# A change to a kernel

A Trainium2 kernel in raw Bass. Each change is traced through the code before it is run; then its result is given, and at the end why.

## The inputs

From the reference program:

~~~python
D_MODEL = 2048
BATCH = 1
SEQ = 256
DEPTH = 2
N_MEM = 256
EPS = 1e-6
N_EVEN = (DEPTH + 1) // 2
N_ODD = DEPTH // 2
SB_HEADS = 4
SB_HEAD_DIM = 256
SB_WIDTH = SB_HEADS * SB_HEAD_DIM
SB_BLOCK = 128
SB_MASK_VALUE = -1e4
POOL_WINDOWS = (2, 4, 8, 16)
POOL_GROUPS = len(POOL_WINDOWS)
POOL_WIDTH = D_MODEL - SB_WIDTH
POOL_GROUP_DIM = POOL_WIDTH // POOL_GROUPS
EVEN_IN = 3 * SB_WIDTH + POOL_WIDTH
GLA_HEADS = 4
GLA_KEY_DIM = D_MODEL // 2
GLA_VAL_DIM = D_MODEL
GLA_HK = GLA_KEY_DIM // GLA_HEADS
GLA_HV = GLA_VAL_DIM // GLA_HEADS
GLA_GATE_RANK = 16
GLA_GATE_NORMALIZER = 16.0
GLA_CHUNK = 64
ODD_IN = 2 * GLA_KEY_DIM + 2 * GLA_VAL_DIM + GLA_GATE_RANK
X_HEADS = 4
X_HEAD_DIM = D_MODEL // X_HEADS
D_FF = -(-8 * D_MODEL // (3 * 256)) * 256
kernel_name = "stickbreak_pool_gla_hybrid_trunk"
F32 = jnp.float32
_drawn_inputs = setup_inputs
def setup_inputs(seed: int = 0) -> dict:
    key = jax.random.key(seed)
    ks = jax.random.split(key, 20)
    def nrm(k, shape, fan_in):
        return jax.random.normal(k, shape, F32) * (fan_in ** -0.5)
    D = D_MODEL
    return {
        "x": jax.random.normal(ks[0], (BATCH, SEQ, D), F32),
        "mem": jax.random.normal(ks[1], (BATCH, N_MEM, D), F32),
        "norms": 1.0 + 0.1 * jax.random.normal(ks[2], (DEPTH, 6, D), F32),
        "mem_norm": 1.0 + 0.1 * jax.random.normal(ks[3], (D,), F32),
        "even_w_in": nrm(ks[4], (N_EVEN, D, EVEN_IN), D),
        "pool_w": nrm(ks[5], (N_EVEN, POOL_GROUPS, POOL_GROUP_DIM, POOL_GROUP_DIM), POOL_GROUP_DIM),
        "pool_scale": 1.0 + 0.1 * jax.random.normal(ks[6], (N_EVEN, POOL_WIDTH), F32),
        "even_w_out": nrm(ks[7], (N_EVEN, D, D), D),
        "odd_w_in": nrm(ks[8], (N_ODD, D, ODD_IN), D),
        "gla_gate_w": nrm(ks[9], (N_ODD, GLA_GATE_RANK, GLA_KEY_DIM), GLA_GATE_RANK),
        "gla_gate_b": 0.1 * jax.random.normal(ks[10], (N_ODD, GLA_KEY_DIM), F32),
        "gla_gnorm": 1.0 + 0.1 * jax.random.normal(ks[11], (N_ODD, GLA_HV), F32),
        "odd_w_out": nrm(ks[12], (N_ODD, GLA_VAL_DIM, D), GLA_VAL_DIM),
        "xattn_wq": nrm(ks[13], (DEPTH, D, D), D),
        "xattn_wk": nrm(ks[14], (DEPTH, D, D), D),
        "xattn_wv": nrm(ks[15], (DEPTH, D, D), D),
        "xattn_wo": nrm(ks[16], (DEPTH, D, D), D),
        "ffn_w_gate": nrm(ks[17], (DEPTH, D, D_FF), D),
        "ffn_w_up": nrm(ks[18], (DEPTH, D, D_FF), D),
        "ffn_w_down": nrm(ks[19], (DEPTH, D_FF, D), D_FF),
    }
def setup_inputs(seed=0):
    import zlib
    import numpy as np
    out = dict(_drawn_inputs(seed))
    spreads = {}
    factors = {}
    for name, (base, spread) in spreads.items():
        noise = np.random.default_rng([zlib.crc32(name.encode()), seed]).standard_normal(out[name].shape)
        drawn = base * np.exp(spread * noise) if base else spread * noise
        out[name] = __import__('jax').numpy.asarray(drawn.astype(out[name].dtype))
    for name, factor in factors.items():
        out[name] = (out[name] * factor).astype(out[name].dtype)
    return out
~~~

## The kernel

This version passes the check below. Parts that the changes do not touch are left out, as marked.

~~~python
from collections import namedtuple
from contextlib import ExitStack
import concourse.bass as bass
from concourse import mybir
F32 = mybir.dt.float32
F32R = mybir.dt.float32r
ALU = mybir.AluOpType
ACT = mybir.ActivationFunctionType
AX_X = mybir.AxisListType.X
P = 128
NB = 512
EPS = 1e-6
MASKED = -1e4
CHUNK = 2048
W_SLOTS = 4
HALF = CHUNK // 2
WIDE = 5
WORK = 4
SUMMED = 11
B11, B12, B22, B21 = 0, 1, 2, 3
Strip = namedtuple("Strip", "c n g a u")
def build(nc, x, mem, norms, mem_norm, even_w_in, pool_w, pool_scale, even_w_out, odd_w_in, gate_w,
          gate_b, gnorm, odd_w_out, wq, wk, wv, wo, w_gate, w_up, w_down, out):
    T, D = x.shape
    MT = T // P
    KT = D // P
    FF = w_gate.shape[2]
    FT = FF // P
    LAYERS = norms.shape[0]
# ... lines 30 to 34 left out
    XH, XD = 4, D // 4
    assert (T, D, MT, KT, LAYERS) == (256, 2048, 2, 16, 2) and FF % NB == 0
    plan = {}
# ... lines 38 to 43 left out
        before = 4 * g - sum(1 for k in loaded_sums if k < g)
# ... lines 45 to 137 left out
    def set_count(l, i, s):
        return SET_ROUNDS * l + 1 + SETS * i + SET_ORDER.index(s) + 1
    def added_by(name, i):
        return 2 * (ADDED.index(name) + i + 1)
    SPILLS = ["x_out0", "gu0", "gla_qk", "x_out1", "gu1"]
    RELOADS = ["x_out0", "gu0", "gla_qk", "mix_out1", "x_out1", "gu1"]
    def kept_count(name):
        return 32 * (SPILLS.index(name) + 1)
    def back_count(name):
        return 16 * (RELOADS.index(name) + 1)
    def turn_counts(name, i):
        pl, k = (plan["gla_qk_end"], 0) if name == "gla_qk" and i else (plan[name], i)
        return pl["r"] + k, pl["rf"] + k
    def roots_until(pre):
        return 2 if pre == "mem_norm" else 4 + 4 * (TURNS.index(pre) + 1)
    def strip_of(name, i=0):
        return plan[name]["strips"][i]
    def sums_used(name, i):
        return strip_of(name, i).c + 6 + W_SLOTS
    def cut(w, s):
        return w.rearrange("(s k p) n -> s p k n", s=4, p=P)[s]
    with ExitStack() as ctx:
        cursor = [(nc.sbuf_base + 31) // 32 * 32]
        def place(name, shape, dt, offset):
            return nc.alloc_sbuf_tensor_at(name, [P] + shape, dt, offset=offset)
# ... lines 163 to 169 left out
        def sem(name):
            return ctx.enter_context(nc.semaphore(name))
        KB = 1024
        wide = [sb(f"wide{k}", [CHUNK]) for k in range(WIDE)]
        w_hi = sb("w_hi", [W_SLOTS, CHUNK], F32R)
        w_sum = place("w_sum", [W_SLOTS, CHUNK], F32, cursor[0])
# ... lines 176 to 182 stand in the diff
        area = cursor[0]
        cursor[0] += 56 * KB
# ... lines 185 to 201 left out
        xg = place("xg", [MT, D], F32, area + 16 * KB)
# ... lines 203 to 211 stand in the diff
        sp_t = place("sp_t", [SBH, 384], F32, area + 38 * KB)
# ... lines 213 to 252 left out
        part = sb("part", [MT])
# ... lines 254 to 269 left out
        ps = ctx.enter_context(nc.psum_tensor("ps", [P, 8, NB], F32))
        kv_dram = nc.dram_tensor("kv_scratch", (LAYERS, 2, P, KT * T), F32, kind="Internal").ap()
        x_dram = nc.dram_tensor("x_scratch", (P, MT * D), F32, kind="Internal").ap()
# ... lines 273 to 282 left out
        x_kept = sem("x_kept")
        x_back = sem("x_back")
        hi_done = sem("hi_done")
        lo_done = sem("lo_done")
        w_used = sem("w_used")
        m0_done = sem("m0_done")
        bank_free = [sem(f"bank_free{i}") for i in range(8)]
        work_full = [None] * WORK + [sem(f"work_full{i}") for i in range(WORK, 8)]
# ... lines 291 to 294 left out
        pv_done = sem("pv_done")
# ... lines 296 to 302 stand in the diff
        pw_in = sem("pw_in")
# ... lines 304 to 360 left out
        hi_ev_at, n_ev = {}, 0
        for name, banks in ([("mem_norm", 8), ("pre_mix0", 8), ("sb_pv", 4), ("pool_map", 8), ("pre_x0", 8),
                             ("x_pv0", 8), ("pre_ff0", 8), ("pre_mix1", 8), ("gla_t", 8), ("pre_x1", 8),
                             ("x_pv1", 8), ("pre_ff1", 8)]):
# ... lines 365 to 419 left out
                    strips("gla_qk", odd_w_in)
                    strips("gla_v", odd_w_in, 2 * GH * GK)
                    strips("gla_r", odd_w_in, 2 * GH * GK + GH * GV)
                    strips("mix_out1", odd_w_out)
# ... lines 424 to 441 left out
        def _(pool):
# ... lines 443 to 467 left out
            def spill_x(xs):
                for m in range(MT):
                    pool.wait_ge(x_done, xs - 1 + m)
                    pool.dma_start(x_dram[:, m * D:(m + 1) * D], xres[:, m, :]).then_inc(x_kept, 16)
            def reload_x(kept, used):
                pool.wait_ge(x_kept, kept_count(kept))
                pool.wait_ge(w_used, used)
                pool.dma_start(xres[:].rearrange("p m n -> p (m n)"), x_dram).then_inc(x_back, 16)
# ... lines 476 to 487 left out
            load_gain(norms[0, 0])
# ... lines 489 to 496 stand in the diff
            for t in range((2 << 3) - 1):
# ... lines 498 to 522 left out
            for l in range(LAYERS):
                if l == 0:
                    load_pre_gain(norms[0, 2])
                    pool.wait_ge(w_used, sums_used("sb_vu", 1))
                    pool.dma_start(xres[:], x.rearrange("(m p) n -> p m n", p=P)).then_inc(x_again, 16)
                    pool.wait_ge(bank_free[7], plan["pool_map"]["r"] + 2)
                    load_gain(norms[0, 1])
                else:
# ... lines 531 to 535 left out
                    for t, q0 in ((0, 0), (1, P)):
                        part = gla_sc[:, :, t, q0:T]
# ... lines 538 to 543 left out
                    pool.wait_ge(gnorm_used, 1)
                    load_gain(norms[1, 1])
# ... lines 546 to 553 stand in the diff
                else:
                    pool.wait_ge(w_used, sums_used("mix_out0", 1))
# ... lines 556 to 565 stand in the diff
                reload_x(f"x_out{l}", sums_used(f"x_out{l}", 1))
                turn_roots()
                spill_x(2 * (3 * l + 2))
                for st in plan[f"gu{l}"]["strips"][1:]:
# ... lines 570 to 579 left out
                pool.wait_ge(w_used, strip_of(f"down{l}", 1).c + B_CHUNK + 6 + W_SLOTS)
# ... lines 581 to 596 left out
        def _(act):
# ... lines 598 to 608 left out
            def split_halves(st, s, halves=range(2)):
# ... lines 610 to 616 left out
                for h in halves:
                    if c == 0 and h:
                        landed(0)
                    part = slice(h * HALF, (h + 1) * HALF)
                    nc.scalar.activation(w_hi[:, c % W_SLOTS, part], src[:, part], ACT.Copy).then_inc(hi_done, 1)
            nothing = lambda: None
# ... lines 623 to 707 left out
            def round_transposes(name, m, chunks=(0,) * 4):
                pl = plan[name]
                for b in range(4):
                    if chunks[b]:
                        act.wait_ge(w_used, chunks[b] + W_SLOTS)
                    act.wait_ge(work_full[WORK + b], pl["rf"] + m + 1)
                    nc.scalar.activation(
                        act_hi[:, 4 * b:4 * b + 4, m * P:(m + 1) * P],
                        ps[:, WORK + b, :].rearrange("p (k t) -> p k t", t=P), ACT.Copy).then_inc(hi_ev, 1)
            def take_m0(st, q, dst, scale=None):
                def run():
                    act.wait_ge(m0_done, st.a + q + 1)
                    nc.scalar.activation(dst, ps[:, 2 * q, :], ACT.Copy, scale=by_token(scale, 0))\
                        .then_inc(bank_free[2 * q], 1)
                return run
            def take_both(st, q, reuse=(), scale=None):
                def run():
                    for m in range(MT):
                        if m == 0:
                            act.wait_ge(m0_done, st.a + q + 1)
                            for free in reuse:
                                act.wait_ge(*free)
                        else:
                            act.wait_ge(w_used, st.c + 4 * q + 4 + W_SLOTS)
                        nc.scalar.activation(nat[:, q, m, :], ps[:, 2 * q + m, :], ACT.Copy,
                                             scale=by_token(scale, m))\
# ... lines 734 to 740 stand in the diff
                        act.wait_ge(rstd_done, roots_until(pre))
                for i, st in enumerate(pl["strips"]):
# ... lines 743 to 748 stand in the diff
                                .then_inc(bank_free[b], 1)
                        return run
                    def reuse(q, i=i):
                        return ((work_full[WORK + 2 * q + 1], pl["rf"] + i),) if pl["rf"] + i else ()
# ... lines 753 to 811 left out
            def output(name, st_next, nxt):
                st, st1 = plan[name]["strips"]
                rest8(st)
                left_squares = lambda: (square_banks([(0, 0)], 0), square_banks([(1, 0)], 1))
                def take_right():
                    for m in range(MT):
                        if m == 0:
                            act.wait_ge(m0_done, st.a + 2)
                        else:
                            act.wait_ge(w_used, st.c + 8 + W_SLOTS)
                        cols, bank = slice(NB, 2 * NB), ps[:, 2 + m, :]
                        nc.scalar.activation(y[:, m, cols], bank, ACT.Copy)
                        nc.scalar.activation(hx[:, m, cols], bank, ACT.Square, accum_out=ssq_part[:, m, 1:2])                            .then_inc(bank_free[2 + m], 1)
                if st1.g is None:
                    lead(st1, left_squares, lambda: (square_banks([(2, 1)], 0), square_banks([(3, 1)], 1)))
                    rest8(st1, before_7=lambda: (square_banks([(0, 2)], 0), square_banks([(1, 2)], 1)))
                else:
                    lead(st1, left_squares, take_right, lambda: token_hi(name))
                    rest11(st1, y[:, 0, 3 * NB:], y[:, 1, 3 * NB:])
                return turn(st_next, last_quad(st1), nxt, st1.g is not None)
# ... lines 832 to 866 left out
            def x_square(m):
                def run():
                    act.wait_ge(x_in, 16)
                    square_x(m, y, hx)
                return run
            for l in range(LAYERS):
                if l:
                    act.wait_ge(kv_out[2 * l - 2], 16)
                mv = plan[f"mv{l}"]["strips"]
                if l == 0:
                    take_k = transposed("mk0", kx, mv[0], before_9=x_square(0),
                                        at_end=x_square(1), scale=rst_mem, pre="mem_norm")
                else:
                    take_k = transposed(f"mk{l}", kx, mv[0], scale=rst_mem, pre="mem_norm")
                def store_k():
                    pl = plan[f"mk{l}"]
                    for b in range(WORK, 8):
# ... lines 884 to 890 stand in the diff
                    round_transposes("pre_mix0", 0, (c + 7, c + 7, c + 10, c + 11))
                natural(mv[1], vx, 2 * NB, strip_of("mk1" if l == 0 else "sb_qk"), store_k, scale=rst_mem,
# ... lines 893 to 906 stand in the diff
                            nc.scalar.activation(zs[:, h, :], ps[:, WORK + h, 0:384], ACT.Copy, scale=SBD ** -0.5)\
# ... lines 908 to 922 left out
                    for b in (4, 6):
                        act.wait_ge(work_full[b], pl["rf"] + 1)
# ... lines 925 to 929 left out
                else:
                    def gate_rank():
                        act.wait_ge(gate_in, 16 * 4)
                        nc.scalar.activation(
                            gw_hi[:].rearrange("p k (r j) -> p k r j", j=RANK),
                            gw_raw[:].unsqueeze(2).broadcast_to([P, KT, 5, RANK]), ACT.Copy).then_inc(gw_done, 1)
# ... lines 936 to 943 left out
                    def gate_parts():
                        for t in range(8):
                            b, j = WORK + t // 2, t % 2
                            part = ps[:, b, j * T:(j + 1) * T]
# ... lines 948 to 959 left out
                    take_k = transposed("gla_qk", qk, v_strips[0], late, scale=rst, pre="pre_mix1", at_lead=gate_rank,
                                        before_8=root_row, before_9=rank_hi, at_end=gate_parts,
                                        behind_left=gate_logs)
# ... lines 963 to 1023 left out
                    split(nxt, 2)
                    silu_r(1, 1)
# ... lines 1026 to 1042 stand in the diff
                        nc.scalar.activation(px[:, h, m, :], ps[:, WORK + h, m * T:(m + 1) * T], ACT.Exp,
                                             bias=xmax[:, h, m:m + 1], scale=xs_scale[:, m:m + 1],
# ... lines 1045 to 1052 stand in the diff
                late = output(f"x_out{l}", strip_of(f"gu{l}"), f"pre_ff{l}")
                pl = plan[f"gu{l}"]
                gu = pl["strips"]
                def silu(i):
                    for m in range(MT):
                        if m == 0:
                            act.wait_ge(m0_done, gu[i].a + 1)
                        elif i == 0:
                            act.wait_ge(w_used, gu[i].c + 4 + W_SLOTS)
                        else:
                            act.wait_ge(w_used, gu[i].c + 9 + W_SLOTS)
                        if i < 2:
                            act.wait_ge(bank_free[2 + m], gu[i].u + 1)
# ... lines 1066 to 1069 left out
                def take_mid(i):
                    for b in range(WORK, 8):
                        act.wait_ge(work_full[b], pl["rf"] + i + 1)
                    nc.scalar.activation(mid[:, 4 * i:4 * i + 4, :], ps[:, WORK:8, 0:T], ACT.Copy)\
                        .then_inc(mid_taken, 1)
                rest8(gu[0], late, lambda: (act.wait_ge(rstd_done, roots_until(f"pre_ff{l}")), silu(0)))
                lead(gu[1], before_2=lambda: token_hi(f"gu{l}"))
                for i in range(1, STRIPS):
                    taken = l * 2 * (STRIPS - 1) + 2 * (i - 1)
                    rest11(gu[i], q_sb[:], p5_sb[:], ((prod_done, taken),) if taken else (),
                           before_9=lambda: take_mid(i - 1))
# ... lines 1081 to 1165 left out
        def _(dve):
# ... lines 1167 to 1303 left out
            def rest_transposes(name, m, banks=range(4)):
                e0 = hi_ev_at[name]
                for b in banks:
                    dve.wait_ge(hi_ev, e0 + 4 * m + b + 1)
# ... lines 1308 to 1311 left out
            def take_m1(st, q, dst, scale=None):
                def run():
                    dve.wait_ge(w_used, st.c + 4 * q + 4 + W_SLOTS)
                    src = ps[:, 2 * q + 1, :]
                    ins = nc.vector.tensor_copy(dst, src) if scale is None else \
# ... lines 1317 to 1329 stand in the diff
                                .then_inc(bank_free[b], 1)
                        return run
                    nx = pl["strips"][i + 1] if i == 0 else nxt
                    if st.g is None:
                        first_sums, other_sums = token_adds(name)
                        rest8(st, nothing, other_sums, lambda: (before_6(), first_sums()) if name == "gla_qk" else
                              (first_sums(), before_6()))
# ... lines 1337 to 1342 stand in the diff
                    before_5 = take_last if i else lambda: (take_last(), second())
                return before_5
            def natural(st, dst, col, nxt, before_5=nothing, before_7=nothing, before_1=nothing, at_end=nothing,
# ... lines 1346 to 1367 left out
            def x_update(m):
                nc.vector.scalar_tensor_tensor(out=xres[:, m, :], in0=y[:, m, :], scalar=rstd[:, m:m + 1],
                                               in1=xres[:, m, :], op0=ALU.mult, op1=ALU.add).then_inc(x_done, 1)
# ... lines 1371 to 1390 left out
            def turn(st, last, nxt, known=False, summed=False, x_ready=(), fresh=False, first_row_zero=False):
# ... lines 1392 to 1414 left out
                def late():
# ... lines 1416 to 1471 left out
            def output(name, st_next, nxt, x_ready, x_again_ready=(), first_row_zero=False):
                strips = plan[name]["strips"]
                first, second = strips
                def scale(i, q):
                    def run():
                        for m in range(MT):
                            if m == 0:
                                dve.wait_ge(m0_done, strips[i].a + q + 1)
                            else:
                                dve.wait_ge(w_used, strips[i].c + 4 * q + 4 + W_SLOTS)
                            scaled_h(2 * q + m, m, 2 * i + q)
                            scaled_y(2 * q + m, m, 2 * i + q).then_inc(y_scaled, 1)
# ... lines 1484 to 1517 left out
                lead(second, scale(0, 0), nothing, lambda: token_lo(name))
                rest11(second, before_7=scale_right, before_9=lambda: snaps_to_banks(second, y[:, 0, 3 * NB:], y[:, 1, 3 * NB:]))
                for m in range(MT):
# ... lines 1521 to 1528 stand in the diff
                        sl = slice(first_tile + 2 * k, first_tile + 2 * k + 2)
                        nc.vector.tensor_tensor(act_lo[:, sl, :], ps[:, b, :].rearrange("p (k t) -> p k t", t=T),
                                                act_hi[:, sl, :].bitcast(F32), ALU.subtract)\
                            .then_inc(bank_free[b], 1)
                    else:
                        for j in range(2):
                            t = 2 * k + j
                            dve.wait_ge(hi_ev, e0 + 2 * k + 2)
                            ins = nc.vector.scalar_tensor_tensor(
                                out=act_lo[:, first_tile + t, :], in0=ps[:, b, j * T:(j + 1) * T],
                                scalar=scale[:, t:t + 1], in1=act_hi[:, first_tile + t, :].bitcast(F32),
                                op0=ALU.mult, op1=ALU.subtract)
                        ins.then_inc(bank_free[b], 1)
            first = strip_of("mk0")
            dve.wait_ge(work_full[4], plan["vec"]["rf"] + 1)
# ... lines 1544 to 1546 left out
            def rest_mem(b, halves):
                e0 = hi_ev_at["mem_norm"]
                for j in range(2):
                    bank = WORK + 2 * (b % 2) + j
                    dve.wait_ge(hi_ev, e0 + 2 * b + j + 1)
# ... lines 1552 to 1564 left out
            def x_normed(m):
                def run():
                    if m == 0:
                        gain_ready()
                        root_ready()
                    normed(m, y, gain)
                return run
            for l in range(LAYERS):
                if l:
                    dve.wait_ge(kv_out[2 * l - 2], 16)
                mv = plan[f"mv{l}"]["strips"]
                take_k = transposed(f"mk{l}", kx, mv[0], scale=rst_mem)
# ... lines 1577 to 1583 stand in the diff
                        before_3=(lambda: rest_transposes("pre_mix0", 0)) if l else nothing)
            for l in range(LAYERS):
                if l == 0:
# ... lines 1587 to 1589 left out
                    def band_less_one():
                        dve.wait_ge(consts_done, 8)
                        for k in range(MT):
                            part = band[:, :, k, k * P:(k + 1) * P]
                            nc.vector.tensor_tensor(part, part, ident[:].unsqueeze(1).broadcast_to([P, 4, P]),
                                                    ALU.subtract).then_inc(band_done, 1)
# ... lines 1596 to 1600 left out
                    def log_weights():
                        for h in range(SBH):
                            dve.wait_ge(work_full[WORK + h], plan["sb_sum"]["rf"] + 1)
# ... lines 1604 to 1616 left out
                else:
# ... lines 1618 to 1642 left out
                    take_k = transposed("gla_qk", qk, v_strips[0], late, scale=rst, at_lead=gate_rank,
                                        before_7=rank_scaled, before_9=rank_lo)
# ... lines 1645 to 1728 left out
                    def last_gate(m):
                        times_gate(m, 1, slice(3 * NB, 4 * NB)).then_inc(o_done, 1)
# ... lines 1731 to 1744 left out
                late = output(f"mix_out{l}", strip_of(f"xq{l}"), f"pre_x{l}",
                              ((x_again, 16) if l == 0 else (x_back, back_count("gla_qk")),),
                              ((x_back, back_count("mix_out1")) if l else (x_again, 32),), l == 0)
                def score_scales():
# ... lines 1749 to 1755 stand in the diff
                                                 AX_X, ALU.max))
                    nc.vector.tensor_tensor(xmax[:, h, :], xden[:, h, :], xs_less, ALU.mult)\
                        .then_inc(max_done, MT)
                def shares(h):
                    dve.wait_ge(exp_done, (l * XH + h) * MT + 2)
                    then(nc.vector.reciprocal(xrec[:, h, :], xden[:, h, :]))
                    for m in range(MT):
# ... lines 1763 to 1783 stand in the diff
                gu = pl["strips"]
                def times_up(m):
                    dve.wait_ge(bank_free[m], gu[0].u + 2)
                    if m == 0:
                        dve.wait_ge(m0_done, gu[0].a + 2)
                    else:
                        dve.wait_ge(w_used, gu[0].c + 8 + W_SLOTS)
# ... lines 1791 to 1793 left out
                def gather(i, taken=False):
                    if not taken:
                        right_banks(gu[i], (q_sb[:], p5_sb[:]))
                    dve.wait_ge(work_full[7], pl["rf"] + i)
                    for m, up in enumerate((q_sb, p5_sb)):
                        dve.wait_ge(bank_free[m], gu[i].u + 2)
                        dve.wait_ge(bank_free[2 + m], gu[i].u + 2)
# ... lines 1801 to 1926 left out
        def _(pe):
# ... lines 1928 to 1930 left out
            def mm(dst, lhs, rhs, start=True, stop=True, loose=False):
                return nc.tensor.matmul(dst, lhs, rhs, start=start, stop=stop, skip_group_check=loose)
# ... lines 1933 to 2077 left out
                def run(m):
                    if left_sem is None:
                        pe.wait_ge(ready_sem, n0 + m + 1)
                    for b in range(4):
                        if left_sem is not None and b % 2 == 0:
                            pe.wait_ge(*((ready_sem, n0 + m + 1) if b else (left_sem, m + 1)))
                        emptied(WORK + b, pl, m)
                        for k in range(4):
                            ins = nc.tensor.transpose(ps[:, WORK + b, k * P:(k + 1) * P],
                                                      src[:, m, (4 * b + k) * P:(4 * b + k + 1) * P], ident[:])
                        ins.then_inc(work_full[WORK + b], 1)
# ... lines 2089 to 2096 left out
            def transposed(name, source=None, sums_at=None, after_first=None, inside=(None,) * 3):
                pl = plan[name]
                for i, st in enumerate(pl["strips"]):
                    def turned(q, i=i):
                        return lambda: transpose_quad(name, i, q)
                    if st.g is None:
                        if source == "mem_norm":
                            opening_mem(st)
                        else:
                            opening(name, source, turned_by[source])
                        quad(st, 1, turned(0))
                    else:
                        strip11(st, sums_at, after_first, inside[0], turned(0), inside[1], inside[2])
                    after_first = turned(1)
                return after_first
            def output(name, nxt, opened=False, ready=None):
                first, second = plan[name]["strips"]
                if not opened:
                    quad(first, 0, ready=ready)
                quad(first, 1)
                if second.g is None:
                    quad(second, 0)
                    quad_by_tile(second, 1, at_end=next_norm(nxt))
                else:
                    strip11(second, name, at_end=next_norm(nxt))
# ... lines 2122 to 2177 left out
            for l in range(LAYERS):
# ... lines 2179 to 2235 left out
                else:
                    def rank():
# ... lines 2238 to 2244 left out
                        dst = ps[0:80, 4, 0:T]
# ... lines 2246 to 2309 left out
                            pe.wait_ge(bank_free[b], plan["pool_map"]["r"] + 2)
# ... lines 2311 to 2324 stand in the diff
                    pe.wait_ge(p_done, (l * XH + h) * MT + 2)
                    emptied(b, plan[f"x_pt{l}"])
# ... lines 2327 to 2329 left out
                                                      px[:, h, m, k * P:(k + 1) * P], ident[:])
# ... lines 2331 to 2352 stand in the diff
                for h in range(1, XH):
                    weighted(h)
                def weighed(s):
                    for g in (2 * s, 2 * s + 1):
                        pe.wait_ge(bank_free[g % 4], plan[f"x_pv{l}"]["u"] + g // 4 + 2)
                output(f"x_out{l}", f"pre_ff{l}", ready=weighed)
                pu = plan[f"gu{l}"]
                gu = pu["strips"]
                def transpose_mid(i):
                    for m in range(MT):
                        if i == 0:
                            pe.wait_ge(bank_free[2 + m], gu[0].u + 2)
# ... lines 2365 to 2446 left out
~~~

## The check

Each version is built for the chip and then run in the instruction-level simulator with its race detector on. The run must end, and the outputs must be finite and agree with the reference within bounds. A version can fail by a data race, a semaphore race, a deadlock, NaN or inf, wrong values, a read of memory that it has not written, or a refusal by the build. The simulator fills memory that was never written with NaN and refuses most reads of bytes that still belong to an earlier tile. The race detector takes semaphore waits and drains, with what follows from them, as order. Queue order serves between TensorE's matmuls and transposes, except in the row-tile case below; on another engine it does not order a compute instruction's write after an earlier compute instruction's read, whatever the distance. It also counts as data races, when nothing orders them, two engines on one PSUM bank and 32-partition quadrant, reads included; two matmuls from different row tiles of one tiling mode into one bank and quadrant; and two Pool instructions in which different Q7 cores both read or both write the same 16 partitions, the cores being counted from each operand's start partition. A wait on an engine's compute instruction covers its earlier compute instructions. Most reads of SBUF or PSUM bytes last written under another tensor's name are refused, padding included.

## Change 1, to the kernel above

~~~diff
--- before.py
+++ after.py
@@ -176,7 +176,9 @@
         w_lo = sb("w_lo", [W_SLOTS, CHUNK], F32R)
         xres_at = cursor[0]
         xres = sb("xres", [MT, D])
+        act_hi_at = cursor[0]
         act_hi = sb("act_hi", [KT, T], F32R)
+        act_lo_at = cursor[0]
         act_lo = sb("act_lo", [KT, T], F32R)
         stage_at = cursor[0]
         nat = sb("nat", [2, MT, NB])
@@ -203,9 +205,16 @@
         hx = place("hx", [MT, D], F32, area + 32 * KB)
         kx = place("kx", [KT, T], F32, area + 16 * KB)
         vx = place("vx", [MT, D], F32, area + 32 * KB)
-        qx = place("qx", [KT, T], F32, area)
+        q_hi = place("q_hi", [KT, T], F32R, area)
+        q_lo = place("q_lo", [KT, T], F32R, xres_at)
+        k_lo = place("k_lo", [KT, T], F32R, area + 16 * KB)
+        k_hi = place("k_hi", [KT, T], F32R, area + 32 * KB)
+        v_raw = place("v_raw", [2 * XH, MT, T], F32, act_lo_at)
+        v_hi = place("v_hi", [2 * XH, MT, T], F32R, act_hi_at)
+        v_lo = place("v_lo", [2 * XH, MT, T], F32R, act_lo_at)
         px = place("px", [XH, MT, T], F32, area + 48 * KB)
-        pxt = place("pxt", [XH, MT, T], F32, area + 16 * KB)
+        pxt_hi = place("pxt_hi", [XH, MT, T], F32R, area + 16 * KB)
+        pxt_lo = place("pxt_lo", [XH, MT, T], F32R, area + 32 * KB)
         qk = place("qk", [KT, T], F32, area)
         vu = place("vu", [MT, D], F32, area + 16 * KB)
         zs = place("zs", [SBH, 384], F32, area + 32 * KB)
@@ -296,7 +305,14 @@
         gain_in = sem("gain_in")
         pre_gain_in = sem("pre_gain_in")
         kv_out = [sem(f"kv_out{i}") for i in range(2 * LAYERS)]
-        kv_in = sem("kv_in")
+        k_in = sem("k_in")
+        v_in = [sem(f"v_in{h}") for h in range(4)]
+        q_rounded = sem("q_rounded")
+        k_rounded = sem("k_rounded")
+        k_split = sem("k_split")
+        v_rounded = sem("v_rounded")
+        v_split = sem("v_split")
+        pt_rounded = sem("pt_rounded")
         small_in = sem("small_in")
         gate_in = sem("gate_in")
         gnorm_in = sem("gnorm_in")
@@ -489,8 +505,8 @@
             roots([0, 1])
             pool.wait_ge(h_done, 2)
             pool.wait_ge(work_full[7], plan[f"mk{LAYERS - 1}"]["rf"] + 2)
-            for s_kv in kv_out:
-                pool.wait_ge(s_kv, 16)
+            for k, s_kv in enumerate(kv_out):
+                pool.wait_ge(s_kv, 16 * (1 + k % 2))
             for g in range(4):
                 nc.gpsimd.memset(band[:, g, :, :], 1.0 / (2 << g)).then_inc(pool_step, 1)
             pool.wait_ge(pool_step, 3 + 4)
@@ -546,8 +562,8 @@
                     load_pre_gain(norms[1, 2])
                     reload_x("gla_qk", sums_used("gla_r", 1))
                     pool.wait_ge(o_done, MT)
-                for s_kv in kv_out:
-                    pool.wait_ge(s_kv, 16)
+                for k, s_kv in enumerate(kv_out):
+                    pool.wait_ge(s_kv, 16 * (1 + k % 2))
                 if l:
                     sum_f4("mix_out1", 1, odd_w_out)
                     reload_x("gla_qk", sums_used("mix_out1", 1))
@@ -556,10 +572,12 @@
                     pool.dma_start(xres[:], x.rearrange("(m p) n -> p m n", p=P)).then_inc(x_again, 16)
                 turn_roots()
                 pool.wait_ge(h_done, 2 * NORMS.index(f"pre_x{l}") + 2)
-                pool.dma_start(kx[:].rearrange("p k t -> p (k t)"), kv_dram[l, 0]).then_inc(kv_in, 16)
+                pool.dma_start(kx[:].rearrange("p k t -> p (k t)"), kv_dram[l, 0]).then_inc(k_in, 16)
                 spill_x(2 * (3 * l + 1))
-                pool.wait_ge(w_used, sums_used(f"xq{l}", 1))
-                pool.dma_start(vx[:].rearrange("p m n -> p (m n)"), kv_dram[l, 1]).then_inc(kv_in, 16)
+                pool.wait_ge(w_used, strip_of(f"xq{l}", 1).c + SUMMED + W_SLOTS)
+                for h in range(XH):
+                    pool.dma_start(v_raw[:, 2 * h:2 * h + 2, :, :].rearrange("p g m n -> p (g m n)"),
+                                   kv_dram[l, 1][:, 1024 * h:1024 * (h + 1)]).then_inc(v_in[h], 16)
                 pool.wait_ge(pv_done, 8 * (l + 1))
                 load_pre_gain(norms[l, 4])
                 load_gain(norms[l, 3])
@@ -734,7 +752,7 @@
                             .then_inc(bank_free[2 * q + m], 1)
                 return run
             def transposed(name, dst, nxt, before_5=nothing, second=nothing, scale=None, pre=None, at_lead=nothing,
-                           before_8=nothing, before_9=nothing, at_end=nothing, behind_left=nothing):
+                           before_8=nothing, before_9=nothing, at_end=nothing, behind_left=nothing, split_t=False):
                 pl = plan[name]
                 def first_use():
                     if scale is not None:
@@ -743,6 +761,13 @@
                     def take_t(q, i=i):
                         def run():
                             b = WORK + 2 * q
+                            if split_t:
+                                for b, k in ((b, 8 * i + 4 * q), (b + 1, 8 * i + 4 * q + 2)):
+                                    act.wait_ge(work_full[b], turn_counts(name, i)[1] + 1)
+                                    nc.scalar.activation(dst[:, k:k + 2, :],
+                                                         ps[:, b, :].rearrange("p (k t) -> p k t", t=T), ACT.Copy)\
+                                        .then_inc(q_rounded, 1)
+                                return
                             act.wait_ge(work_full[b], turn_counts(name, i)[1] + 1)
                             nc.scalar.activation(dst[:, 8 * i + 4 * q:8 * i + 4 * q + 2, :],
                                                  ps[:, b, :].rearrange("p (k t) -> p k t", t=T), ACT.Copy)\
@@ -884,7 +909,7 @@
                         act.wait_ge(bank_free[b], pl["r"] + 3)
                     act.dma_start(kv_dram[l, 0], kx[:].rearrange("p k t -> p (k t)")).then_inc(kv_out[2 * l], 16)
                 if l:
-                    act.wait_ge(kv_out[2 * l - 1], 16)
+                    act.wait_ge(kv_out[2 * l - 1], 16 * MT)
                 natural(mv[0], vx, 0, mv[1], take_k, scale=rst_mem)
                 def round_x():
                     c = mv[1].c
@@ -893,14 +918,16 @@
                         before_3=round_x if l else nothing)
                 for b in range(4):
                     act.wait_ge(bank_free[b], mv[1].u + 2)
-                act.dma_start(kv_dram[l, 1], vx[:].rearrange("p m n -> p (m n)")).then_inc(kv_out[2 * l + 1], 16)
+                for m in range(MT):
+                    act.dma_start(kv_dram[l, 1].rearrange("p (g m n) -> p m g n", m=MT, n=T)[:, m, :, :],
+                                  vx[:, m, :].rearrange("p (g n) -> p g n", n=T)).then_inc(kv_out[2 * l + 1], 16)
             for l in range(LAYERS):
                 if l == 0:
                     round_transposes("pre_mix0", 1)
                     vu_strips = plan["sb_vu"]["strips"]
                     take_k = transposed("sb_qk", qk, vu_strips[0])
-                    for s_kv in kv_out:
-                        act.wait_ge(s_kv, 16)
+                    for k, s_kv in enumerate(kv_out):
+                        act.wait_ge(s_kv, 16 * (1 + k % 2))
                     def scores():
                         for h in range(SBH):
                             act.wait_ge(work_full[WORK + h], plan["sb_z"]["rf"] + 1)
@@ -1026,17 +1053,32 @@
                     split(nxt, 3)
                     round_transposes("gla_t", 1)
                 late = output(f"mix_out{l}", strip_of(f"xq{l}"), f"pre_x{l}")
-                take_q = transposed(f"xq{l}", qx, strip_of(f"x_out{l}"), late)
+                def round_k(i):
+                    def run():
+                        act.wait_ge(k_in, 16 * (l + 1))
+                        act.wait_ge(w_used, sums_used(f"xq{l}", 1))
+                        nc.scalar.activation(k_hi[:, 8 * i:8 * i + 8, :], kx[:, 8 * i:8 * i + 8, :], ACT.Copy)\
+                            .then_inc(k_rounded, 1)
+                    return run
+                take_q = transposed(f"xq{l}", q_hi, strip_of(f"x_out{l}"), late, before_9=round_k(0),
+                                    at_end=round_k(1), split_t=True)
                 act.wait_ge(xs_ready, 2 * (l + 1))
                 def take_pt(h):
                     act.wait_ge(work_full[WORK + h], plan[f"x_pt{l}"]["rf"] + 1)
-                    nc.scalar.activation(pxt[:, h, :, :], ps[:, WORK + h, :].rearrange("p (k t) -> p k t", t=T), ACT.Copy)\
-                        .then_inc(bank_free[WORK + h], 1)
+                    nc.scalar.activation(pxt_hi[:, h, :, :], ps[:, WORK + h, :].rearrange("p (k t) -> p k t", t=T),
+                                         ACT.Copy).then_inc(pt_rounded, 1)
+                def round_v(h):
+                    act.wait_ge(v_in[h], 16 * (l + 1))
+                    nc.scalar.activation(v_hi[:, 2 * h:2 * h + 2, :, :], v_raw[:, 2 * h:2 * h + 2, :, :], ACT.Copy)\
+                        .then_inc(v_rounded, 1)
                 for h in range(XH):
                     if h == 0:
                         take_q()
+                    if h == 2:
+                        round_v(0)
                     if h == 3:
                         take_pt(0)
+                        take_pt(1)
                     for m in range(MT):
                         k = (l * XH + h) * MT + m
                         act.wait_ge(max_done, k + 1)
@@ -1045,8 +1087,13 @@
                                              accum_out=xden[:, h, m:m + 1]).then_inc(exp_done, 1)
                     act.wait_ge(exp_done, (l * XH + h) * MT + 2)
                     act.sem_inc(bank_free[WORK + h], 1)
+                round_v(1)
                 take_pt(2)
+                take_pt(3)
+                round_v(2)
                 for g in range(8):
+                    if g == 2:
+                        round_v(3)
                     act.wait_ge(pv_done, 8 * l + g + 1)
                     nc.scalar.activation(act_hi[:, 2 * g:2 * g + 2, :], ps[:, g % 4, :].rearrange("p (k t) -> p k t", t=T),
                                          ACT.Copy).then_inc(hi_ev, 1)
@@ -1317,13 +1364,24 @@
                         nc.vector.tensor_scalar(dst, src, scale[:, 1:2], None, ALU.mult)
                     ins.then_inc(bank_free[2 * q + 1], 1)
                 return run
+            q_taken = [0]
             def transposed(name, dst, nxt, before_6=nothing, second=nothing, scale=None, at_lead=nothing,
-                           before_7=nothing, before_9=nothing):
+                           before_7=nothing, before_9=nothing, at_end=nothing, q_hi=None, q_free=None):
                 pl, before_5 = plan[name], before_6
                 for i, st in enumerate(pl["strips"]):
                     def take_t(q, i=i):
                         def run():
                             b = WORK + 2 * q + 1
+                            if q_hi is not None:
+                                dve.wait_ge(*q_free)
+                                for b, k in ((b - 1, 8 * i + 4 * q), (b, 8 * i + 4 * q + 2)):
+                                    q_taken[0] += 1
+                                    dve.wait_ge(q_rounded, q_taken[0])
+                                    nc.vector.tensor_tensor(dst[:, k:k + 2, :],
+                                                            ps[:, b, :].rearrange("p (k t) -> p k t", t=T),
+                                                            q_hi[:, k:k + 2, :].bitcast(F32), ALU.subtract)\
+                                        .then_inc(bank_free[b], 1)
+                                return
                             dve.wait_ge(work_full[b], turn_counts(name, i)[1] + 1)
                             nc.vector.tensor_copy(dst[:, 8 * i + 4 * q + 2:8 * i + 4 * q + 4, :],
                                                   ps[:, b, :].rearrange("p (k t) -> p k t", t=T))\
@@ -1337,6 +1395,7 @@
                         lead(nx, take_t(0), at_lead, lambda: token_lo(name))
                     else:
                         rest11(st, before_5, before_7, before_9)
+                        at_end()
                         lead(nx, nothing, lambda: (right_banks(st, (nat[:, 1, 0, :], nat[:, 1, 1, :]), scale),
                                                    take_t(0)()))
                     take_last = take_t(1)
@@ -1521,8 +1580,8 @@
                     dve.wait_ge(bank_free[m], second.u + 1)
                 return turn(st_next, last_quad(second), nxt, True, True, x_again_ready,
                             first_row_zero=first_row_zero)
-            def rest_tiles(name, banks, first_tile, scale=None):
-                e0 = hi_ev_at[name]
+            def rest_tiles(name, banks, first_tile, scale=None, skipped=0):
+                e0 = hi_ev_at[name] + skipped
                 for k, b in enumerate(banks):
                     if scale is None:
                         dve.wait_ge(hi_ev, e0 + k + 1)
@@ -1577,7 +1636,7 @@
                 if l == 0:
                     take_last, take_k = take_k, lambda: (take_last(), x_roots())
                 if l:
-                    dve.wait_ge(kv_out[2 * l - 1], 16)
+                    dve.wait_ge(kv_out[2 * l - 1], 16 * MT)
                 natural(mv[0], vx, 0, mv[1], take_k, nothing if l else x_normed(0), scale=rst_mem)
                 natural(mv[1], vx, 2 * NB, strip_of("mk1" if l == 0 else "sb_qk"), nothing,
                         nothing if l else x_normed(1), scale=rst_mem,
@@ -1749,7 +1808,16 @@
                     root_ready()
                     nc.vector.tensor_scalar(xs_scale, rst, XD ** -0.5, None, ALU.mult).then_inc(xs_ready, 1)
                     nc.vector.tensor_scalar(xs_less, rst, -XD ** -0.5, None, ALU.mult).then_inc(xs_ready, 1)
-                take_q = transposed(f"xq{l}", qx, strip_of(f"x_out{l}"), late, second=score_scales)
+                def rest_k(i):
+                    def run():
+                        dve.wait_ge(k_rounded, 2 * l + i + 1)
+                        nc.vector.tensor_tensor(k_lo[:, 8 * i:8 * i + 8, :], kx[:, 8 * i:8 * i + 8, :],
+                                                k_hi[:, 8 * i:8 * i + 8, :].bitcast(F32), ALU.subtract)\
+                            .then_inc(k_split, 1)
+                    return run
+                take_q = transposed(f"xq{l}", q_lo, strip_of(f"x_out{l}"), late, second=score_scales,
+                                    before_9=rest_k(0), at_end=rest_k(1), q_hi=q_hi,
+                                    q_free=(x_kept, kept_count(f"x_out{l}")))
                 def largest(h):
                     dve.wait_ge(work_full[WORK + h], plan[f"x_s{l}"]["rf"] + 1)
                     then(nc.vector.tensor_reduce(xden[:, h, :], ps[:, WORK + h, :].rearrange("p (m t) -> p m t", t=T),
@@ -1763,21 +1831,35 @@
                         nc.vector.tensor_scalar(px[:, h, m, :], px[:, h, m, :], xrec[:, h, m:m + 1], None, ALU.mult)\
                             .then_inc(p_done, 1)
                 def take_pt(h):
-                    dve.wait_ge(work_full[WORK + h], plan[f"x_pt{l}"]["rf"] + 1)
-                    nc.vector.tensor_copy(pxt[:, h, :, :], ps[:, WORK + h, :].rearrange("p (k t) -> p k t", t=T))\
+                    dve.wait_ge(pt_rounded, XH * l + h + 1)
+                    nc.vector.tensor_tensor(pxt_lo[:, h, :, :],
+                                            ps[:, WORK + h, :].rearrange("p (k t) -> p k t", t=T),
+                                            pxt_hi[:, h, :, :].bitcast(F32), ALU.subtract)\
                         .then_inc(bank_free[WORK + h], 1)
+                def rest_v(h):
+                    dve.wait_ge(v_rounded, XH * l + h + 1)
+                    part = slice(2 * h, 2 * h + 2)
+                    nc.vector.tensor_tensor(v_lo[:, part, :, :], v_raw[:, part, :, :],
+                                            v_hi[:, part, :, :].bitcast(F32), ALU.subtract).then_inc(v_split, 1)
                 largest(0)
                 take_q()
                 shares(0)
                 largest(1)
                 shares(1)
+                rest_v(0)
                 largest(2)
+                take_pt(0)
+                shares(2)
                 take_pt(1)
-                shares(2)
                 largest(3)
                 shares(3)
+                rest_v(1)
+                take_pt(2)
                 take_pt(3)
-                rest_tiles(f"x_pv{l}", [k % 4 for k in range(8)], 0)
+                rest_v(2)
+                rest_tiles(f"x_pv{l}", [0, 1], 0)
+                rest_v(3)
+                rest_tiles(f"x_pv{l}", [2, 3, 0, 1, 2, 3], 4, skipped=2)
                 late = output(f"x_out{l}", strip_of(f"gu{l}"), f"pre_ff{l}", (),
                               ((x_back, back_count(f"x_out{l}")),))
                 pl = plan[f"gu{l}"]
@@ -2311,14 +2393,16 @@
                 output(f"mix_out{l}", f"pre_x{l}", l == 1, mixed)
                 turn_q = transposed(f"xq{l}", f"pre_x{l}", f"xq{l}")
                 pl = plan[f"x_s{l}"]
-                pe.wait_ge(kv_in, 32 * (l + 1))
+                pe.wait_ge(k_split, 2 * (l + 1))
                 def scored(h):
                     b = WORK + h
                     emptied(b, plan[f"x_s{l}"])
                     for m in range(MT):
-                        for d in range(4):
-                            ins = mm(ps[:, b, m * T:(m + 1) * T], qx[:, 4 * h + d, m * P:(m + 1) * P],
-                                     kx[:, 4 * h + d, :], d == 0, d == 3)
+                        for q_part, k_part in ((q_hi, k_hi), (q_lo, k_hi), (q_hi, k_lo)):
+                            for d in range(4):
+                                ins = mm(ps[:, b, m * T:(m + 1) * T], q_part[:, 4 * h + d, m * P:(m + 1) * P],
+                                         k_part[:, 4 * h + d, :], q_part is q_hi and k_part is k_hi and d == 0,
+                                         k_part is k_lo and d == 3)
                     ins.then_inc(work_full[b], 1)
                 def turn_shares(h):
                     b = WORK + h
@@ -2331,22 +2415,24 @@
                     ins.then_inc(work_full[b], 1)
                 def weighted(h):
                     pe.wait_ge(bank_free[WORK + h], plan[f"x_pt{l}"]["r"] + 2)
+                    pe.wait_ge(v_split, XH * l + h + 1)
                     for g in (2 * h, 2 * h + 1):
                         b = g % 4
                         pe.wait_ge(bank_free[b], plan[f"x_pv{l}"]["u"] + g // 4 + 1)
                         for d in range(2):
-                            t = 2 * g + d
-                            for k in range(2):
-                                ins = mm(ps[:, b, d * T:(d + 1) * T], vx[:, k, t * P:(t + 1) * P],
-                                         pxt[:, h, k, :], k == 0, k == 1)
+                            for v_part, p_part in ((v_hi, pxt_hi), (v_lo, pxt_hi), (v_hi, pxt_lo)):
+                                for k in range(MT):
+                                    ins = mm(ps[:, b, d * T:(d + 1) * T], v_part[:, g, k, d * P:(d + 1) * P],
+                                             p_part[:, h, k, :], v_part is v_hi and p_part is pxt_hi and k == 0,
+                                             p_part is pxt_lo and k == 1)
                         ins.then_inc(pv_done, 1)
                 scored(0)
                 turn_q()
                 scored(1)
                 scored(2)
                 turn_shares(0)
+                scored(3)
                 turn_shares(1)
-                scored(3)
                 turn_shares(2)
                 weighted(0)
                 turn_shares(3)
~~~

### Trace

1. Hunks in order.
   - Allocation: `q_hi` at area, `q_lo` at `xres_at`, `k_lo` over `kx`, `k_hi` at area+32K, `v_raw`/`v_lo` over `act_lo`, `v_hi` over `act_hi`, `pxt_hi` at +16K, `pxt_lo` at +32K.
   - Semaphores: `kv_in` becomes `k_in` and `v_in[4]`, with round/split counters added.
   - Pool: `kv_out` waits become 16 or 32; V is loaded in four pieces.
   - ACT: `transposed(split_t)`, V store in two DMAs, `round_k`, `round_v`, new `take_pt`.
   - DVE: q remainder, `rest_k`, `rest_v`, `take_pt`, `rest_tiles(skipped)`.
   - PE: three products in `scored` and `weighted`, and `scored(3)` ahead of `turn_shares(1)`.

2. V layout. The store writes `"p (g m n) -> p m g n"` with m=2, n=256, so g=8 and each m carries 2048 values. Head h reads columns 1024h to 1024h+1023, which are g=2h and 2h+1 over both m. PE reads `v_hi[:, g, k, d*P:(d+1)*P]`, the column 256g+128d = 128t of the old `vx`. For g=7, d=1 that is 1920, the last tile. The layout agrees.

3. `kv_out` counts. Odd entries get two increments of 16, and every printed wait on them asks 32: `16 * (1 + k % 2)` or `16 * MT`. The even ones keep 16. No wait asks for a partial value of the pair.

4. q split. ACT writes `q_hi[k:k+2]` from banks 4,5 (q=0) or 6,7 (q=1) and counts `q_rounded`. DVE waits `q_taken` = 1..8 in layer 0 and 9..16 in layer 1, then increments `bank_free[b]` once per bank. Before, ACT freed one and DVE the other, so totals are unchanged. Both run i=0 q=0, i=0 q=1, i=1 q=0, i=1 q=1. ACT and DVE reads of one bank are ordered by `q_rounded`.

5. Is `q_lo` over `xres` safe? DVE waits `(x_kept, kept_count)`: 32 for x_out0, and 128 for x_out1 after the spills x_out0, gu0, gla_qk, x_out1. Each spill adds 32. Pool spills after `h_done` and `x_done`; `late` runs in the first strip before `lead(nx, take_t(0), ...)`, so no cycle appears. The reload into `xres` waits `sums_used(x_out, 1)`, which PE reaches only after `scored`. Where the token sums of xq lie is in left-out lines. The old `vx` load at area+32K waited on `sums_used(xq, 1)`, as `round_k` does now, which points at that area rather than `xres`; nothing printed shows a clash.

6. Is ACT now overwriting y bytes still read by DVE? Tiles 0..7 lie in `y[:,0,:]`. The work bank is filled by PE behind the same chain that guarded ACT's old half of these tiles.

7. K split. `round_k(0)` waits `k_in` 16(l+1) and `w_used` c+6+W_SLOTS. At `before_9` six chunks are needed for slot reuse anyway (9-4=5, the sixth). DVE `rest_k(0)` waits 2l+1 and subtracts in place over `kx`, elementwise, half by half, after ACT's read of that half. `rest_k(1)` waits ACT's `at_end`; even if ACT's next lead comes first, that needs only the rest of the strip, whose remainders DVE has made before `at_end`. PE waits `k_split` 2(l+1). This closes, and each operand is read under the name of its last writer.

8. `scored` dependencies. `scored(0)` in bank 4 waits for DVE's i=1 q=0 release, later than q tiles 0..3. `scored(3)` in bank 7 waits for the last release, after tiles 12..15. `q_hi` writes are covered through DVE's wait on `q_rounded`. Start is set only for hi×hi at d=0 and stop only at the last product; the two m groups in a bank run one after another, so a cleared bit hurts no open group, by the Trainium skill's PSUM page.

9. `pxt` overlays. `pxt_hi[h]` is 2 KiB at +16K+2K·h, the bytes of `k_lo` tiles 2h and 2h+1; all four heads cover tiles 0..7, used by `scored(0)` and `scored(1)`. `pxt_lo` covers `k_hi` tiles 0..7 alike. The first write waits on `turn_shares(0)`, after `scored(2)` on PE. Matmuls complete in program order, as the Trainium skill's TensorE page states. Closed.

10. V placement. The V DMA waits `w_used` c+11+W_SLOTS, every chunk of the xq strip, so `act_lo` and `act_hi` are no longer read. `v_hi[g]` is 2 KiB, exactly `act_hi` tiles 2g and 2g+1. ACT overwrites these after `pv_done` 8l+g+1. DVE overwrites `act_lo` tiles after `hi_ev`, which follows that. `round_v(3)` writes v tiles g=6,7 when ACT has written only tiles 0..3. In-place `v_lo` follows `v_rounded`, and PE waits for `v_split` XH·l+h+1.

11. Does the new order deadlock?
   - ACT: exp(0), exp(1), round_v(0), exp(2), take_pt(0), take_pt(1), exp(3), round_v(1), take_pt(2), take_pt(3), round_v(2).
   - DVE: shares(1), rest_v(0), largest(2), take_pt(0), shares(2), take_pt(1), largest(3), shares(3), rest_v(1), take_pt(2), take_pt(3), rest_v(2).
   - PE: scored(2), turn_shares(0), scored(3), turn_shares(1), turn_shares(2), weighted(0), turn_shares(3).

   ACT's take_pt(1) needs turn_shares(1), hence shares(1) and `scored(3)`, whose bank 7 is free. DVE's largest(2) precedes its take_pt(0), so exp(2) can run. `weighted(0)` needs rest_v(0) and DVE's take_pt(0), both done before take_pt(3). No cycle.

12. Tail. `weighted(1)` uses banks 2,3; `weighted(2)` needs banks 0,1 back, from `rest_tiles([0, 1])`. ACT does g=0,1, then round_v(3), so DVE's rest_v(3) can complete and `weighted(3)` follows. The second `rest_tiles` has `skipped=2` and first tile 4, waiting e0+3 to e0+8, matching g=2..7.

13. Bank conflicts and legality. `take_pt` on DVE waits `pt_rounded` XH·l+h+1 before reading the bank ACT read. Each subtraction has at most one PSUM input, and all start at partition 0. Matmul operands are F32R on both sides, written by ACT or DVE as F32R. Net SBUF growth is zero, since every new tensor is a placement.

14. Weighing. No fault emerges. The riskiest access is `q_lo` over `xres`, closed for the spill by the `x_kept` wait; what remains is the unseen home of the xq token sums. V over `act_hi`/`act_lo` closes by `pv_done` and `hi_ev`. The forecast is a pass.

Verdict before the run: it passes the check (chance of passing: 78 in 100).

### Result

The version read memory that it had not written, or went out of bounds.

~~~text
RuntimeError: Attempt to read data for sbuf tensor xres_57 (id: 14) accessed memory that's potentially conflicting with
  - q_lo_82 (line 162, 
~~~

## Trying a fix

The message refuses a read under the name `xres_57` because its bytes now belong to `q_lo_82`. The change places `q_lo` at `xres_at`, and DVE's q remainders fill all 16 KiB. `x_kept` protects the spill only. `output(f"x_out{l}", ...)` passes `()` for `x_ready`, so the old kernel still counted on `xres` there, whereas both `mix_out` calls name a load. The first reload comes after `sums_used(f"x_out{l}", 1)`. The refused read is therefore likely DVE's early residual read inside `output`, in lines left out. The repair must restore `xres` from `x_dram` once `scored` has read `q_lo`, and make that early reader wait. Pool's `pv_done` wait already follows every `scored`; a reload there serves both layers, with its own place in `RELOADS`.

~~~diff
--- before.py
+++ after.py
@@ -141,5 +141,5 @@
         return 2 * (ADDED.index(name) + i + 1)
     SPILLS = ["x_out0", "gu0", "gla_qk", "x_out1", "gu1"]
-    RELOADS = ["x_out0", "gu0", "gla_qk", "mix_out1", "x_out1", "gu1"]
+    RELOADS = ["x_pv0", "x_out0", "gu0", "gla_qk", "mix_out1", "x_pv1", "x_out1", "gu1"]
     def kept_count(name):
         return 32 * (SPILLS.index(name) + 1)
@@ -580,4 +580,5 @@
                                    kv_dram[l, 1][:, 1024 * h:1024 * (h + 1)]).then_inc(v_in[h], 16)
                 pool.wait_ge(pv_done, 8 * (l + 1))
+                reload_x(f"x_out{l}", sums_used(f"xq{l}", 1))
                 load_pre_gain(norms[l, 4])
                 load_gain(norms[l, 3])
@@ -1861,5 +1862,6 @@
                 rest_v(3)
                 rest_tiles(f"x_pv{l}", [2, 3, 0, 1, 2, 3], 4, skipped=2)
-                late = output(f"x_out{l}", strip_of(f"gu{l}"), f"pre_ff{l}", (),
+                late = output(f"x_out{l}", strip_of(f"gu{l}"), f"pre_ff{l}",
+                              ((x_back, back_count(f"x_pv{l}")),),
                               ((x_back, back_count(f"x_out{l}")),))
                 pl = plan[f"gu{l}"]
~~~

The reload writes `xres` under its own name after PE has finished with `q_lo`, and DVE waits for it as it does in `mix_out`. `back_count` shifts the later counts by itself. No space is added, and the reload waits only for `x_kept`, `w_used` and `pv_done`, all reached before DVE needs it. What remains is an unseen reader ahead of the `x_ready` wait, a raw `x_back` count, or a writer over `xres` not ordered behind that read. Chance of passing: 77 in 100.

The patched version passed the check.

The run confirms that restoring `xres` before `output` ends the fault, with the shifted counts; the patched version was not run on a chip. It does not show which lines made the refused read, so the try's "likely DVE's early residual read" stays a guess at left-out lines. The patch cures the fault and keeps the change. The reload waits for `pv_done`, later than the end of `scored(3)` that the bytes of `q_lo` need; Pool already waited for `pv_done` at that place.

## Why change 1 failed

Most reads of bytes last written under another tensor's name are refused under the old one; this comes from the check. Before the change q went to `qx` at `area`, so no printed line wrote over x in `xres` between the pre_x turn and `output`. That a reader still counted on it there is what the message and the passing patch bear out; its lines are left out. The `x_kept` wait only proves that a copy went to DRAM.

On a chip. It would read q remainders where x is expected and would most likely give wrong values (not run); the reading lines are not printed.

The trace in hindsight. Step 5 went wrong. It asked "Is `q_lo` over `xres` safe?" and answered with "DVE waits `(x_kept, kept_count)`" and the later reload. Both protect against overwriting too early. Neither shows that x is back before its next reader, and step 5 took that for granted.

The printed code gave the hint: `output` has separate `x_ready` and `x_again_ready` arguments, and the `x_out` call left the first one empty.

Step 5's "nothing printed shows a clash" holds for the printed lines only, and some readers of `xres` are in lines left out, so it does not make the placement safe. Step 14's "closed for the spill" is true of the spill alone; its error is to say that only the home of the xq token sums remains open, and that "No fault emerges". Step 6 is also unsupported: it says "Tiles 0..7 lie in `y[:,0,:]`", but the placement of `y` is not printed.

To carry over. When a new tensor is placed over a live buffer that has been spilled, check the reload before every later reader as well as the spill before the overwrite. An empty ready argument at a call can be a sign that the old contents were still relied on.
